# A change to a kernel

A Trainium2 kernel in Tile. Each change is traced through the code before it is run; then its result is given, and at the end why.

## The inputs

From the reference program:

~~~python
D_MODEL = 1024
BATCH = 1
SEQ = 512
DEPTH = 1
CHUNK = 64
Q_BLOCK = 128
SB_HEADS = 8
SB_HEAD_DIM = D_MODEL // SB_HEADS
SB_WIDTH = SB_HEADS * SB_HEAD_DIM
RET_HEADS = 4
RET_KEY_DIM = D_MODEL // RET_HEADS
RET_VAL_DIM = D_MODEL // RET_HEADS
RET_QK_WIDTH = RET_HEADS * RET_KEY_DIM
RET_WIDTH = RET_HEADS * RET_VAL_DIM
ROPE_BASE = 10000.0
EPS = 1e-6
SPLIT_SIZES = (SB_WIDTH, SB_WIDTH, SB_WIDTH, SB_WIDTH,
               RET_QK_WIDTH, RET_QK_WIDTH, RET_WIDTH, RET_WIDTH,
               D_MODEL, D_MODEL)
IN_COLS = sum(SPLIT_SIZES)
SPLIT_POINTS = tuple(int(v) for v in np.cumsum(SPLIT_SIZES)[:-1])
kernel_name = "hybrid_stickbreak_retention_gated_block"
_drawn_inputs = setup_inputs
def setup_inputs(seed: int = 0) -> dict:
    key = jax.random.key(seed)
    ks = jax.random.split(key, 10)
    f32 = jnp.float32
    x = jax.random.normal(ks[0], (BATCH, SEQ, D_MODEL), f32)
    norm_gain = 1.0 + 0.05 * jax.random.normal(ks[1], (DEPTH, D_MODEL), f32)
    w_in = jax.random.normal(ks[2], (DEPTH, D_MODEL, IN_COLS), f32) * D_MODEL ** -0.5
    b_merge = 0.01 * jax.random.normal(ks[3], (DEPTH, 2, D_MODEL), f32)
    sb_q_gain = 1.0 + 0.05 * jax.random.normal(ks[4], (DEPTH, SB_HEAD_DIM), f32)
    sb_k_gain = 1.0 + 0.05 * jax.random.normal(ks[5], (DEPTH, SB_HEAD_DIM), f32)
    ret_out_gain = 1.0 + 0.05 * jax.random.normal(ks[6], (DEPTH, RET_HEADS, RET_VAL_DIM), f32)
    w_branch_sb = jax.random.normal(ks[7], (DEPTH, SB_WIDTH, D_MODEL), f32) * SB_WIDTH ** -0.5
    w_branch_ret = jax.random.normal(ks[8], (DEPTH, RET_WIDTH, D_MODEL), f32) * RET_WIDTH ** -0.5
    w_out = jax.random.normal(ks[9], (DEPTH, D_MODEL, D_MODEL), f32) * D_MODEL ** -0.5
    return {"x": x, "norm_gain": norm_gain, "w_in": w_in, "b_merge": b_merge,
            "sb_q_gain": sb_q_gain, "sb_k_gain": sb_k_gain, "ret_out_gain": ret_out_gain,
            "w_branch_sb": w_branch_sb, "w_branch_ret": w_branch_ret, "w_out": w_out}
def setup_inputs(seed=0):
    import zlib
    import numpy as np
    out = dict(_drawn_inputs(seed))
    spreads = {}
    factors = {'b_merge': 8.0, 'sb_q_gain': 8.0, 'sb_k_gain': 8.0, 'ret_out_gain': 3.656}
    for name, (base, spread) in spreads.items():
        noise = np.random.default_rng([zlib.crc32(name.encode()), seed]).standard_normal(out[name].shape)
        drawn = base * np.exp(spread * noise) if base else spread * noise
        out[name] = __import__('jax').numpy.asarray(drawn.astype(out[name].dtype))
    for name, factor in factors.items():
        out[name] = (out[name] * factor).astype(out[name].dtype)
    return out
~~~

## The kernel

This version passes the check below.

~~~python
from contextlib import ExitStack
import concourse.bass as bass
from concourse import mybir
from concourse.masks import make_identity
from concourse._compat import with_exitstack
F32 = mybir.dt.float32
F32R = mybir.dt.float32r
AF = mybir.ActivationFunctionType
ALU = mybir.AluOpType
P = 128
S = 512
D = 1024
NT = S // P
NK = D // P
SBH = 8
HD = 128
RH = 4
EPS = 1e-6
MASKED = -1e30
C_Q, C_K, C_V, C_G = 0, 1024, 2048, 3072
C_RQ, C_RK, C_RV, C_RG = 4096, 5120, 6144, 7168
C_MA, C_MB = 8192, 9216
V_NG, V_BM, V_QG, V_KG, V_RG, V_N = 0, 8, 24, 25, 26, 34
V_ROOM, M_ROOM = 66, 112
RAW_BUFS = 2
V_BUFS = 14
N_IDLE = 8
W_QK, W_Z, W_W = 8, 1, 1
W_RQ, W_RZ, W_RO, W_RN = 8, 2, 2, 5
class Interleaver:
    def __init__(self):
        self.side = []
        self.wait = 0
    def add(self, gen):
        self.side.append(gen)
    def resume(self):
        try:
            self.wait = next(self.side[0])
        except StopIteration:
            self.side.pop(0)
            self.wait = 0
    def step(self):
        self.wait -= 1
        while self.side and self.wait <= 0:
            self.resume()
    def drain(self, ready):
        while not ready():
            self.resume()
@with_exitstack
def hybrid_block(ctx, tc, x, x_t, vecs, w_in, w_a, w_b, w_o, cos_t, sin_t, decay, out):
    nc = tc.nc
    PSUM = bass.MemoryType.PSUM
    const = ctx.enter_context(tc.tile_pool(name="const", bufs=1))
    wpool = ctx.enter_context(tc.tile_pool(name="wpool", bufs=2))
    big = ctx.enter_context(tc.tile_pool(name="big", bufs=1))
    tmp = ctx.enter_context(tc.tile_pool(name="tmp", bufs=4))
    small = ctx.enter_context(tc.tile_pool(name="small", bufs=3))
    ps_mm = ctx.enter_context(tc.tile_pool(name="ps_mm", bufs=5, space=PSUM))
    ps_a = ctx.enter_context(tc.tile_pool(name="ps_a", bufs=3, space=PSUM))
    work = Interleaver()
    def f32(ap):
        return ap.bitcast(F32)
    def matmul(*a, **k):
        tc.keep_in_program_order(nc.tensor.matmul(*a, **k))
    def transpose(*a):
        tc.keep_in_program_order(nc.tensor.transpose(*a))
    def mm3(ps, a, b, first, last):
        matmul(ps, a[0], b[0], start=first, stop=False)
        matmul(ps, a[0], b[1], start=False, stop=False)
        matmul(ps, a[1], b[0], start=False, stop=last)
    def side_psum(name):
        return ps_a.tile([P, S], F32, tag="a", name=name)
    def T_tile(name, dtype=F32R):
        return big.tile([P, 4, S], dtype, tag="T", bufs=4, name=name)
    def G_tile(name):
        return big.tile([P, S], F32, tag="G", bufs=8, name=name)
    def O_pair(name):
        return [big.tile([P, S], F32R, tag="O", bufs=16, name=f"{name}_{q}") for q in range(2)]
    wT_pair = [const.tile([P, NT, S], F32R, name=f"wT_{q}") for q in range(2)]
    def tmp_tile(name):
        return tmp.tile([P, S], F32, tag="tmp", name=name)
    def split(hi, lo, src):
        nc.scalar.copy(hi, src)
        nc.vector.tensor_sub(lo, src, f32(hi))
    def load(dst, src):
        tc.keep_in_program_order(nc.sync.dma_start(dst, src))
    def load_weights(dst, w, k, n, blocks):
        rows = w[k * P : (k + n) * P, :].rearrange("(a p) c -> p a c", p=P)
        c0, width = blocks[0]
        if len(blocks) == 1:
            load(dst, rows[:, :, c0 : c0 + width])
            return
        step = blocks[1][0] - c0
        for a in range(n):
            src = rows[:, a, c0 - c0 % step : c0 - c0 % step + 2 * step].rearrange("p (b c) -> p b c", b=2)
            load(
                dst[:, a, :].rearrange("p (b c) -> p b c", b=2),
                src[:, :, c0 % step : c0 % step + width],
            )
    zero = const.tile([P, 1], F32, name="zero")
    nc.gpsimd.memset(zero, 0.0)
    warm = const.tile([P, 1], F32, name="warm")
    nc.scalar.activation(warm, zero, AF.Sigmoid)
    vec = const.tile([P, V_ROOM], F32, name="vec")[:, :V_N]
    xT_hi = const.tile([P, NK, S], F32R, name="xT_hi")
    xT_lo = const.tile([P, NK, S], F32R, name="xT_lo")
    def first_loads():
        raws = [wpool.tile([P, 2, S], F32, tag="raw", bufs=RAW_BUFS, name=f"first_raw{k}") for k in range(2)]
        xt = [T_tile(f"xt{hf}", F32) for hf in range(2)]
        for k in range(NK):
            ks = slice(k * P, (k + 1) * P)
            if k < 4:
                load_weights(raws[k // 2][:, k % 2 : k % 2 + 1, :], w_in, k, 1, ((C_Q, 256), (C_K, 256)))
            load(xt[k // 4][:, k % 4, :], x_t[ks, :])
            if k == 0:
                load(vec, vecs)
        for k in range(NK):
            r = xt[k // 4][:, k % 4, :]
            g = vec[:, V_NG + k : V_NG + k + 1]
            nc.scalar.activation(xT_hi[:, k, :], r, AF.Copy, scale=g)
            nc.vector.scalar_tensor_tensor(
                xT_lo[:, k, :], r, g, f32(xT_hi[:, k, :]), op0=ALU.mult, op1=ALU.subtract
            )
        return raws
    first = first_loads()
    idle = const.tile([P, S], mybir.dt.bfloat16, name="idle")
    nc.vector.memset(idle, 0.0)
    pi = side_psum("pi")
    for j in range(N_IDLE):
        matmul(pi, idle[:, :P], idle, start=True, stop=True)
    ident = const.tile([P, P], F32, name="ident")
    make_identity(nc, ident)
    neg_mask = const.tile([P, P], F32, name="neg_mask")
    nc.gpsimd.memset(neg_mask, 0.0)
    nc.gpsimd.affine_select(
        out=neg_mask, in_=neg_mask, pattern=[[-1, P]], base=0, channel_multiplier=1,
        compare_op=ALU.is_gt, fill=MASKED,
    )
    for t in wT_pair:
        nc.vector.tensor_copy(t[:, NT - 1, (NT - 2) * P : (NT - 1) * P], zero.broadcast_to([P, P]))
    m_half = const.tile([P, M_ROOM], F32, name="m_half")[:, :16]
    nc.gpsimd.memset(m_half, -0.5)
    def rsqrt(dst, ssq, n, width):
        t = small.tile([P, 16], F32, tag="ms", name="ms")
        nc.vector.tensor_scalar(t[:, :width], ssq, 1.0 / n, EPS, op0=ALU.mult, op1=ALU.add)
        nc.gpsimd.tensor_tensor(dst, t[:, :width], m_half[:, :width], op=ALU.pow)
    def load_split(name, w, blocks):
        for k in range(0, NK, 2):
            with tc.high_priority():
                if name == "qk0" and k < 4:
                    raw = first[k // 2]
                else:
                    raw = wpool.tile([P, 2, S], F32, tag="raw", bufs=RAW_BUFS, name=f"{name}_raw{k}")
                    load_weights(raw, w, k, 2, blocks)
                hi = wpool.tile([P, 2, S], F32R, tag="whi", name=f"{name}_hi{k}")
                lo = wpool.tile([P, 2, S], F32R, tag="wlo", name=f"{name}_lo{k}")
                if name == "qk0" and k < 4:
                    for j in range(2):
                        nc.vector.tensor_copy(hi[:, j, :], raw[:, j, :])
                        nc.vector.tensor_sub(lo[:, j, :], raw[:, j, :], f32(hi[:, j, :]))
                else:
                    split(hi, lo, raw)
            for j in range(2):
                yield k + j, hi[:, j, :], lo[:, j, :]
    def dense(name, act, w, blocks, rows):
        ps = [ps_mm.tile([P, S], F32, tag="mm", name=f"{name}_ps{j}") for j in range(4)]
        late = []
        for k, hi, lo in load_split(name, w, blocks):
            if name == "fin1" and k >= NK - 2:
                late.append((k, act(k), (hi, lo)))
                continue
            ahi, alo = act(k)
            if name == "qk0" and k < 2:
                for a, b in ((ahi, hi), (ahi, lo), (alo, hi)):
                    for j in range(4):
                        matmul(ps[j], a[:, j * P : (j + 1) * P], b, start=k == 0 and a is ahi and b is hi, stop=False)
                continue
            for j in range(4):
                js = slice(j * P, (j + 1) * P)
                if rows:
                    mm3(ps[j], (ahi[:, js], alo[:, js]), (hi, lo), k == 0, k == NK - 1)
                else:
                    mm3(ps[j], (hi[:, js], lo[:, js]), (ahi, alo), k == 0, k == NK - 1)
                if j % 2 == 1 and not (k == NK - 1 and j == 3):
                    work.step()
        for j in range(4 if late else 0):
            for k, a, b in late:
                mm3(ps[j], [t[:, j * P : (j + 1) * P] for t in a], b, False, k == NK - 1)
        return ps
    def proj(name, blocks, rows):
        return dense(name, lambda k: (xT_hi[:, k, :], xT_lo[:, k, :]), w_in, blocks, rows)
    rx = const.tile([P, NT], F32, name="rx")
    rx2 = const.tile([P, NT], F32, name="rx2")
    rb = const.tile([P, S], F32, name="rb")
    cr = const.tile([P, S], F32, name="cr")
    sr = const.tile([P, S], F32, name="sr")
    def token_norm():
        yield 9
        ssx = small.tile([P, NT], F32, tag="ssx", bufs=1, name="ssx")
        ts = []
        for hf in range(2):
            t = T_tile(f"x{hf}", F32).rearrange("p a s -> p (a s)").rearrange("p (b d) -> p b d", b=2)
            ts.append(t)
            load(t, x[2 * hf * P : (2 * hf + 2) * P, :].rearrange("(b p) d -> p b d", p=P))
        for hf, t in enumerate(ts):
            for j in range(2):
                tb = 2 * hf + j
                s2 = small.tile([P, 2], F32, tag="s2", name="s2")
                sq = tmp.tile([P, S], F32, tag="sq", bufs=1, name="sqx")
                for c in range(2):
                    nc.scalar.activation(sq, t[:, j, c * S : (c + 1) * S], AF.Square, accum_out=s2[:, c : c + 1])
                nc.vector.tensor_add(ssx[:, tb : tb + 1], s2[:, 0:1], s2[:, 1:2])
        rsqrt(rx, ssx, D, NT)
        nc.gpsimd.tensor_mul(rx2, rx, rx)
        yield 1
    def token_norm_rows():
        load(cr, cos_t)
        load(sr, sin_t)
        yield 5
        pr = side_psum("pr")
        for tb in range(NT):
            rc = tmp.tile([P, P], F32, tag="rc", bufs=2, name="rc")
            nc.vector.tensor_copy(rc, rx[:, tb : tb + 1].broadcast_to([P, P]))
            matmul(pr[:, tb * P : (tb + 1) * P], rc, ident, start=True, stop=True)
        nc.vector.tensor_copy(rb, pr)
        nc.gpsimd.tensor_mul(cr, cr, rb)
        nc.gpsimd.tensor_mul(sr, sr, rb)
        yield 1
    qk_parts = {}
    def qk_group(p):
        ps = proj(f"qk{p}", ((C_Q + 256 * p, 256), (C_K + 256 * p, 256)), True)
        ss = small.tile([P, NT, 4], F32, tag="ss", name=f"ss{p}")
        raws = []
        for tb in range(NT):
            raw = tmp.tile([P, 4, P], F32, tag="qraw", bufs=4, name=f"qraw{p}_{tb}")
            nc.scalar.copy(raw, ps[tb].rearrange("p (h d) -> p h d", h=4))
            raws.append(raw)
        for tb in range(NT):
            sq = tmp.tile([P, 4, P], F32, tag="sq", bufs=1, name="sqq")
            nc.scalar.activation(sq, raws[tb], AF.Square)
            nc.vector.reduce_sum(ss[:, tb, :], sq, axis=mybir.AxisListType.X)
        rr = small.tile([P, NT, 4], F32, tag="rr", name=f"rr{p}")
        nc.vector.tensor_mul(ss, ss, rx2.rearrange("p (b o) -> p b o", o=1).broadcast_to([P, NT, 4]))
        rsqrt(rr.rearrange("p b h -> p (b h)"), ss.rearrange("p b h -> p (b h)"), HD, 16)
        nc.gpsimd.tensor_mul(rr, rr, rx.rearrange("p (b o) -> p b o", o=1).broadcast_to([P, NT, 4]))
        for tb in range(NT):
            nc.gpsimd.tensor_tensor(
                raws[tb], raws[tb],
                rr[:, tb, :].rearrange("p (h o) -> p h o", o=1).broadcast_to([P, 4, P]), op=ALU.mult,
            )
        def post():
            hi, lo = T_tile(f"qk_hi{p}"), T_tile(f"qk_lo{p}")
            yield W_QK
            for tb in range(NT):
                pt = side_psum(f"pqk{p}_{tb}").rearrange("p (h d) -> p h d", h=4)
                for j in range(4):
                    transpose(pt[:, j, :], raws[tb][:, j, :], ident)
                ts = slice(tb * P, (tb + 1) * P)
                for c, a in ((V_QG, 0), (V_KG, 2)):
                    g = vec[:, c : c + 1]
                    nc.scalar.activation(hi[:, a : a + 2, ts], pt[:, a : a + 2, :], AF.Copy, scale=g)
                    nc.vector.scalar_tensor_tensor(
                        lo[:, a : a + 2, ts], pt[:, a : a + 2, :], g, f32(hi[:, a : a + 2, ts]),
                        op0=ALU.mult, op1=ALU.subtract,
                    )
                yield 1
            qk_parts[p] = (hi, lo)
        work.add(post())
        if p == 0:
            work.add(token_norm_rows())
    def v_group(name, c0):
        ps = proj(name, ((c0, S),), True)
        got = []
        for sb in range(NT):
            hi = big.tile([P, S], F32R, tag="V", bufs=V_BUFS, name=f"{name}_hi{sb}")
            lo = big.tile([P, S], F32R, tag="V", bufs=V_BUFS, name=f"{name}_lo{sb}")
            r = rx[:, sb : sb + 1]
            nc.scalar.activation(hi, ps[sb], AF.Copy, scale=r)
            nc.vector.scalar_tensor_tensor(lo, ps[sb], r, f32(hi), op0=ALU.mult, op1=ALU.subtract)
            got.append((hi, lo))
        return got
    def silu_group(name, c0):
        ps = proj(name, ((c0, S),), False)
        got = []
        for j in range(4):
            g = G_tile(f"{name}_{j}")
            nc.vector.tensor_mul(g, ps[j], rb)
            got.append(g)
        for j in range(4):
            sg = tmp_tile(f"{name}_s{j}")
            nc.scalar.activation(sg, got[j], AF.Sigmoid)
            nc.vector.tensor_mul(got[j], got[j], sg)
        return got
    def gate_group(name, c0, vb):
        ps = proj(name, ((c0, S),), False)
        got = []
        for j in range(4):
            g = G_tile(f"{name}_{j}")
            nc.vector.tensor_mul(g, ps[j], rb)
            nc.scalar.activation(g, g, AF.Sigmoid, bias=vec[:, vb + j : vb + j + 1])
            got.append(g)
        return got
    sc = HD ** -0.5
    oa = {}
    def attention(heads, ready, v, gates):
        blocks = [(h, b) for h in heads for b in range(NT)]
        beta = {}
        def scores(h, b):
            hi, lo = qk_parts[h // 2]
            a, n = h % 2, (b + 1) * P
            ts = slice(b * P, n)
            z = side_psum(f"z{h}_{b}")
            m = max(n, 256)
            mm3(z[:, :m], (hi[:, a, ts], lo[:, a, ts]), (hi[:, 2 + a, :m], lo[:, 2 + a, :m]), True, True)
            nc.vector.tensor_add(z[:, ts], z[:, ts], neg_mask)
            bt = tmp.tile([P, S], F32, tag="beta", bufs=3, name=f"beta{h}_{b}")
            keep = tmp.tile([P, S], F32, tag="keep", bufs=2, name=f"keep{h}_{b}")
            nc.scalar.activation(keep[:, :n], z[:, :n], AF.Sigmoid, scale=-sc)
            nc.scalar.activation(bt[:, :n], z[:, :n], AF.Sigmoid, scale=sc)
            nc.vector.tensor_tensor_scan(
                keep[:, :n][:, ::-1], keep[:, :n][:, ::-1], zero.broadcast_to([P, n]), 1.0,
                op0=ALU.mult, op1=ALU.add,
            )
            nc.vector.tensor_mul(bt[:, : n - 1], bt[:, : n - 1], keep[:, 1:n])
            beta[h, b] = bt
        def weights(h, b):
            hi, lo = wT_pair
            bt = beta.pop((h, b))
            pw = side_psum(f"pw{h}_{b}").rearrange("p (i t) -> p i t", t=P)
            for i in range(b + 1):
                transpose(pw[:, i, :], bt[:, i * P : (i + 1) * P], ident)
            ts = slice(b * P, (b + 1) * P)
            split(hi[:, : b + 1, ts], lo[:, : b + 1, ts], pw[:, : b + 1, :])
        def values(h):
            hi, lo = wT_pair
            po = side_psum(f"po{h}")
            cs = slice((h % 4) * P, (h % 4 + 1) * P)
            vv = v()
            for i in range(NT):
                t0 = min(i, NT - 2) * P
                mm3(po[:, t0:], (vv[i][0][:, cs], vv[i][1][:, cs]), (hi[:, i, t0:], lo[:, i, t0:]),
                    i == 0, i == NT - 1)
            o = tmp_tile(f"oa{h}")
            nc.vector.tensor_mul(o, po, gates()[h % 4])
            oa[h] = O_pair(f"oa{h}")
            split(oa[h][0], oa[h][1], o)
        for n in range(len(blocks) + 3):
            if n < len(blocks):
                scores(*blocks[n])
                yield W_Z
            if n >= 3 and blocks[n - 3][1] == NT - 1:
                while not ready():
                    yield 1
                values(blocks[n - 3][0])
                yield W_Z
            if 2 <= n < len(blocks) + 2:
                weights(*blocks[n - 2])
                yield W_W
    def rope_group(h):
        banks = proj(f"rqk{h}", ((C_RQ + 256 * h, 256), (C_RK + 256 * h, 256)), False)
        ps = banks[:2]
        hi, lo = T_tile(f"rqk_hi{h}"), T_tile(f"rqk_lo{h}")
        ps[2:] = [big.tile([P, S], F32, tag="O", bufs=16, name=f"rk{h}_{j}") for j in range(2)]
        for j in range(2):
            nc.scalar.copy(ps[2 + j], banks[2 + j])
        for a in range(2):
            t1, t2 = ps[2 * a], ps[2 * a + 1]
            m = [tmp_tile(f"rm{h}_{a}_{j}") for j in range(4)]
            nc.vector.tensor_mul(m[0], t1, cr)
            nc.vector.tensor_mul(m[2], t1, sr)
            nc.vector.tensor_mul(m[1], t2, sr)
            nc.vector.tensor_mul(m[3], t2, cr)
            nc.vector.tensor_sub(m[0], m[0], m[1])
            nc.vector.tensor_add(m[2], m[2], m[3])
            for j in range(2):
                split(hi[:, 2 * a + j, :], lo[:, 2 * a + j, :], m[2 * j])
        return hi, lo
    ob = {}
    def retention(h, qk, v, gates):
        hi, lo = qk
        dec = tmp.tile([P, S], F32, tag="dec", bufs=1, name=f"dec{h}")
        load(dec, decay[h])
        pT = wT_pair
        yield W_RQ
        for i in range(NT):
            n = S - i * P
            z = side_psum(f"rz{h}_{i}")
            ks = slice(i * P, (i + 1) * P)
            t0 = min(i, NT - 2) * P
            for d in range(2):
                mm3(z[:, t0:], (hi[:, 2 + d, ks], lo[:, 2 + d, ks]), (hi[:, d, t0:], lo[:, d, t0:]),
                    d == 0, d == 1)
            pf = tmp_tile(f"pf{h}_{i}")
            nc.vector.tensor_mul(pf[:, :n], z[:, i * P :], dec[:, :n])
            split(pT[0][:, i, i * P :], pT[1][:, i, i * P :], pf[:, :n])
            yield W_RZ
        yield 1
        c0 = (h % 2) * 256
        ss = small.tile([P, NT], F32, tag="rss", name=f"rss{h}")
        raws = []
        while h // 2 not in rv:
            yield 1
        vv = v()
        for b2 in range(2):
            po = side_psum(f"ro{h}_{b2}").rearrange("p (b e) -> p b e", b=2)
            for j in range(2):
                b = 2 * b2 + j
                ts = slice(b * P, (b + 1) * P)
                for i in range(b + 1):
                    mm3(po[:, j, :], (pT[0][:, i, ts], pT[1][:, i, ts]),
                        (vv[i][0][:, c0 : c0 + 256], vv[i][1][:, c0 : c0 + 256]), i == 0, i == b)
            raw = tmp.tile([P, 2, 256], F32, tag="qraw", bufs=4, name=f"roraw{h}_{b2}")
            nc.scalar.copy(raw, po)
            sq = tmp.tile([P, 2, 256], F32, tag="sq", bufs=1, name="sqr")
            nc.scalar.activation(sq, raw, AF.Square)
            nc.vector.reduce_sum(ss[:, 2 * b2 : 2 * b2 + 2], sq, axis=mybir.AxisListType.X)
            raws.append(raw)
            yield W_RO
        rr = small.tile([P, NT], F32, tag="rrr", name=f"rrr{h}")
        rsqrt(rr, ss, 256, NT)
        for b2 in range(2):
            nc.gpsimd.tensor_tensor(
                raws[b2], raws[b2],
                rr[:, 2 * b2 : 2 * b2 + 2].rearrange("p (b o) -> p b o", o=1).broadcast_to([P, 2, 256]), op=ALU.mult,
            )
        yield W_RN
        while h // 2 not in rg:
            yield 1
        for e in range(2):
            pt = side_psum(f"rt{h}_{e}")
            for b in range(NT):
                transpose(pt[:, b * P : (b + 1) * P], raws[b // 2][:, b % 2, e * P : (e + 1) * P], ident)
            o = tmp_tile(f"ob{h}_{e}")
            c = V_RG + 2 * h + e
            nc.vector.scalar_tensor_tensor(
                o, pt, vec[:, c : c + 1], gates()[2 * (h % 2) + e], op0=ALU.mult, op1=ALU.mult
            )
            ob[2 * h + e] = O_pair(f"ob{h}_{e}")
            split(ob[2 * h + e][0], ob[2 * h + e][1], o)
            yield 1
    def branch_act(parts):
        def act(k):
            work.drain(lambda: k in parts)
            return parts[k]
        return act
    v, sg, rv, rg = {}, {}, {}, {}
    work.add(token_norm())
    qk_group(0)
    work.add(attention((0, 1), lambda: 0 in sg, lambda: v[0], lambda: sg[0]))
    v[0] = v_group("v0", C_V)
    sg[0] = silu_group("sg0", C_G)
    qk_group(1)
    work.add(attention((2, 3), lambda: 0 in sg, lambda: v[0], lambda: sg[0]))
    qk_group(2)
    work.add(attention((4, 5), lambda: 1 in sg, lambda: v[1], lambda: sg[1]))
    v[1] = v_group("v1", C_V + S)
    sg[1] = silu_group("sg1", C_G + S)
    qk_group(3)
    work.add(attention((6, 7), lambda: 1 in sg, lambda: v[1], lambda: sg[1]))
    rv[0] = v_group("rv0", C_RV)
    pa = []
    for g in range(2):
        m = gate_group(f"ma{g}", C_MA + S * g, V_BM + 4 * g)
        ps = dense(f"pa{g}", branch_act(oa), w_a, ((S * g, S),), False)
        t = T_tile(f"pa{g}", F32)
        for j in range(4):
            nc.vector.tensor_mul(t[:, j, :], ps[j], m[j])
        pa.append(t)
    def ret(h):
        rq = rope_group(h)
        work.add(retention(h, rq, lambda: rv[h // 2], lambda: rg[h // 2]))
    ret(0)
    rg[0] = silu_group("rg0", C_RG)
    ret(1)
    rv[1] = v_group("rv1", C_RV + S)
    ret(2)
    rg[1] = silu_group("rg1", C_RG + S)
    ret(3)
    mt = []
    xr = {}
    def residual(g):
        yield 13
        for tb in range(NT):
            xr[g, tb] = G_tile(f"xr{g}_{tb}")
            load(xr[g, tb], x[tb * P : (tb + 1) * P, g * S : (g + 1) * S])
    mb = [gate_group(f"mb{g}", C_MB + S * g, V_BM + 8 + 4 * g) for g in range(2)]
    for g in range(2):
        m = mb[g]
        ps = dense(f"pb{g}", branch_act(ob), w_b, ((S * g, S),), False)
        hi, lo = T_tile(f"mg_hi{g}"), T_tile(f"mg_lo{g}")
        for j in range(4):
            t = tmp_tile(f"mg{g}_{j}")
            nc.vector.tensor_mul(t, ps[j], m[j])
            nc.vector.tensor_add(t, t, pa[g][:, j, :])
            split(hi[:, j, :], lo[:, j, :], t)
        mt.append((hi, lo))
        work.add(residual(g))
    for g in range(2):
        ps = dense(f"fin{g}", lambda k: tuple(t[:, k % 4, :] for t in mt[k // 4]), w_o, ((S * g, S),), True)
        queue = nc.scalar if g == 0 else nc.sync
        for tb in range(NT):
            n = S // 2 if g == 1 and tb == NT - 1 else S
            for c in range(0, S, n):
                cs = slice(c, c + n)
                nc.vector.tensor_add(xr[g, tb][:, cs], ps[tb][:, cs], xr[g, tb][:, cs])
                queue.dma_start(out[tb * P : (tb + 1) * P, g * S + c : g * S + c + n], xr[g, tb][:, cs])
_OUT_SHAPE = (1, S, D)
def _tables():
    import numpy as np
    f = np.float32
    inv = f(10000.0) ** (-np.arange(0, 256, 2, dtype=f) / f(256))
    ang = np.arange(S, dtype=f)[:, None] * inv[None, :]
    cos = np.ascontiguousarray(np.cos(ang).T.astype(f))
    sin = np.ascontiguousarray(np.sin(ang).T.astype(f))
    s = np.arange(P)[:, None]
    t = np.arange(S)[None, :]
    seen = (s // 64) <= (t // 64)
    dec = np.zeros((RH, P, S), f)
    for h in range(RH):
        lg = np.log1p(-np.exp2(-5.0 - h))
        dec[h] = np.where(seen, np.exp(lg * np.abs(t - s)) / 16.0, 0.0)
    return cos, sin, dec
def kernel(x, norm_gain, w_in, b_merge, sb_q_gain, sb_k_gain, ret_out_gain, w_branch_sb, w_branch_ret, w_out):
    import numpy as np
    import concourse.bacc as bacc
    import concourse.tile as tile
    from concourse.bass_utils import run_bass_kernel_spmd
    vecs = np.concatenate(
        [
            np.asarray(norm_gain).reshape(NK, P).T,
            np.asarray(b_merge).reshape(2 * NK, P).T,
            np.asarray(sb_q_gain).reshape(1, P).T,
            np.asarray(sb_k_gain).reshape(1, P).T,
            np.asarray(ret_out_gain).reshape(2 * RH, P).T,
        ],
        axis=1,
    )
    cos, sin, dec = _tables()
    arrays = {
        "x": np.asarray(x).reshape(S, D),
        "x_t": np.asarray(x).reshape(S, D).T,
        "vecs": vecs,
        "w_in": np.asarray(w_in).reshape(D, -1),
        "w_a": np.asarray(w_branch_sb).reshape(D, D),
        "w_b": np.asarray(w_branch_ret).reshape(D, D),
        "w_o": np.asarray(w_out).reshape(D, D),
        "cos": cos,
        "sin": sin,
        "decay": dec,
    }
    arrays = {f"in_{n}": np.ascontiguousarray(a) for n, a in arrays.items()}
    nc = bacc.Bacc("TRN2", target_bir_lowering=False, num_devices=1, dynamic_dma_scratch_size=1024)
    args = [nc.dram_tensor(n, a.shape, mybir.dt.from_np(a.dtype), kind="ExternalInput").ap() for n, a in arrays.items()]
    args.append(nc.dram_tensor("out_y", (S, D), F32, kind="ExternalOutput").ap())
    with tile.TileContext(nc) as tc:
        hybrid_block(tc, *args)
    r = run_bass_kernel_spmd(nc, [arrays], core_ids=[0])
    return r.results[0]["out_y"].reshape(_OUT_SHAPE)
~~~

## The check

Each version is built for the chip and then run in the instruction-level simulator with its race detector on. The run must end, and the outputs must be finite and agree with the reference within bounds. A version can fail by a data race, a semaphore race, a deadlock, NaN or inf, wrong values, a read of memory that it has not written, or a refusal by the build. The simulator fills memory that was never written with NaN and refuses most reads of bytes that still belong to an earlier tile. Tile gives a tile its slot at its first write; tiles of one tag take their slots in the order in which the code first writes them, while other ready work may be reordered; a deadlock over slots is found when the kernel is built.

## Change 1, to the kernel above

~~~diff
--- before.py
+++ after.py
@@ -20,10 +20,11 @@
 C_Q, C_K, C_V, C_G = 0, 1024, 2048, 3072
 C_RQ, C_RK, C_RV, C_RG = 4096, 5120, 6144, 7168
 C_MA, C_MB = 8192, 9216
+B11, B12, B21, B22 = range(4)
+H = S // 2
 V_NG, V_BM, V_QG, V_KG, V_RG, V_N = 0, 8, 24, 25, 26, 34
 V_ROOM, M_ROOM = 66, 112
 RAW_BUFS = 2
-V_BUFS = 14
 N_IDLE = 8
 W_QK, W_Z, W_W = 8, 1, 1
 W_RQ, W_RZ, W_RO, W_RN = 8, 2, 2, 5
@@ -47,7 +48,7 @@
         while not ready():
             self.resume()
 @with_exitstack
-def hybrid_block(ctx, tc, x, x_t, vecs, w_in, w_a, w_b, w_o, cos_t, sin_t, decay, out):
+def hybrid_block(ctx, tc, x, x_t, vecs, w_in, w_rv, w_a, w_b, w_o, cos_t, sin_t, decay, out):
     nc = tc.nc
     PSUM = bass.MemoryType.PSUM
     const = ctx.enter_context(tc.tile_pool(name="const", bufs=1))
@@ -74,8 +75,15 @@
         return big.tile([P, 4, S], dtype, tag="T", bufs=4, name=name)
     def G_tile(name):
         return big.tile([P, S], F32, tag="G", bufs=8, name=name)
+    def O_tile(name):
+        return big.tile([P, 2, S], F32R, tag="O", bufs=8, name=name)
     def O_pair(name):
-        return [big.tile([P, S], F32R, tag="O", bufs=16, name=f"{name}_{q}") for q in range(2)]
+        t = O_tile(name)
+        return [t[:, q, :] for q in range(2)]
+    def V_tile(name, dtype=F32R):
+        return big.tile([P, 4, S], dtype, tag="V", bufs=4, name=name)
+    def bk_tile(name, dtype=F32):
+        return tmp.tile([P, 2, S], dtype, tag="bk", bufs=3, name=name)
     wT_pair = [const.tile([P, NT, S], F32R, name=f"wT_{q}") for q in range(2)]
     def tmp_tile(name):
         return tmp.tile([P, S], F32, tag="tmp", name=name)
@@ -123,7 +131,7 @@
             )
         return raws
     first = first_loads()
-    idle = const.tile([P, S], mybir.dt.bfloat16, name="idle")
+    idle = tmp.tile([P, 2 * S], mybir.dt.bfloat16, tag="tmp", name="idle")[:, :S]
     nc.vector.memset(idle, 0.0)
     pi = side_psum("pi")
     for j in range(N_IDLE):
@@ -206,7 +214,7 @@
             for j in range(2):
                 tb = 2 * hf + j
                 s2 = small.tile([P, 2], F32, tag="s2", name="s2")
-                sq = tmp.tile([P, S], F32, tag="sq", bufs=1, name="sqx")
+                sq = tmp_tile("sqx")
                 for c in range(2):
                     nc.scalar.activation(sq, t[:, j, c * S : (c + 1) * S], AF.Square, accum_out=s2[:, c : c + 1])
                 nc.vector.tensor_add(ssx[:, tb : tb + 1], s2[:, 0:1], s2[:, 1:2])
@@ -219,7 +227,7 @@
         yield 5
         pr = side_psum("pr")
         for tb in range(NT):
-            rc = tmp.tile([P, P], F32, tag="rc", bufs=2, name="rc")
+            rc = tmp_tile("rc")[:, :P]
             nc.vector.tensor_copy(rc, rx[:, tb : tb + 1].broadcast_to([P, P]))
             matmul(pr[:, tb * P : (tb + 1) * P], rc, ident, start=True, stop=True)
         nc.vector.tensor_copy(rb, pr)
@@ -236,7 +244,7 @@
             nc.scalar.copy(raw, ps[tb].rearrange("p (h d) -> p h d", h=4))
             raws.append(raw)
         for tb in range(NT):
-            sq = tmp.tile([P, 4, P], F32, tag="sq", bufs=1, name="sqq")
+            sq = tmp_tile("sqq").rearrange("p (h d) -> p h d", h=4)
             nc.scalar.activation(sq, raws[tb], AF.Square)
             nc.vector.reduce_sum(ss[:, tb, :], sq, axis=mybir.AxisListType.X)
         rr = small.tile([P, NT, 4], F32, tag="rr", name=f"rr{p}")
@@ -270,15 +278,137 @@
             work.add(token_norm_rows())
     def v_group(name, c0):
         ps = proj(name, ((c0, S),), True)
-        got = []
+        hi, lo = V_tile(f"{name}_hi"), V_tile(f"{name}_lo")
         for sb in range(NT):
-            hi = big.tile([P, S], F32R, tag="V", bufs=V_BUFS, name=f"{name}_hi{sb}")
-            lo = big.tile([P, S], F32R, tag="V", bufs=V_BUFS, name=f"{name}_lo{sb}")
-            r = rx[:, sb : sb + 1]
-            nc.scalar.activation(hi, ps[sb], AF.Copy, scale=r)
-            nc.vector.scalar_tensor_tensor(lo, ps[sb], r, f32(hi), op0=ALU.mult, op1=ALU.subtract)
-            got.append((hi, lo))
-        return got
+            v_rows(hi, lo, sb, ps[sb])
+        return [(hi[:, sb, :], lo[:, sb, :]) for sb in range(NT)]
+    def v_rows(hi, lo, sb, src):
+        r = rx[:, sb : sb + 1]
+        nc.scalar.activation(hi[:, sb, :], src, AF.Copy, scale=r)
+        nc.vector.scalar_tensor_tensor(lo[:, sb, :], src, r, f32(hi[:, sb, :]), op0=ALU.mult, op1=ALU.subtract)
+    def quarter(w, q):
+        return w[q].rearrange("p (k c) -> p k c", k=4)
+    def add_from(dst, src):
+        nc.gpsimd.dma_start(dst, src, accum_op=ALU.add)
+    def halves(t):
+        return t[:, :, :H], t[:, :, H:]
+    sums = {}
+    def token_sums():
+        xt = [V_tile(f"xs{hf}", F32) for hf in range(2)]
+        for hf in range(2):
+            load(xt[hf], x_t[4 * hf * P : 4 * (hf + 1) * P, :].rearrange("(k p) t -> p k t", p=P))
+        for hf in range(2):
+            for k in range(4):
+                r = xt[hf][:, k, :]
+                nc.scalar.activation(r, r, AF.Copy, scale=vec[:, V_NG + 4 * hf + k : V_NG + 4 * hf + k + 1])
+        (x11, x21), (x12, x22) = halves(xt[0]), halves(xt[1])
+        def made(name, t):
+            hi, lo = (O_tile(f"{name}_{q}").rearrange("p a (b t) -> p (a b) t", b=2) for q in ("hi", "lo"))
+            split(hi, lo, t)
+            sums[name] = (hi, lo)
+        nc.gpsimd.tensor_sub(x22, x21, x22)
+        made("s1", x22)
+        nc.gpsimd.tensor_sub(x21, x11, x21)
+        made("s3", x21)
+        nc.gpsimd.tensor_sub(x22, x22, x11)
+        made("s2", x22)
+        nc.gpsimd.tensor_add(x12, x12, x22)
+        made("n4", x12)
+    def quarter_sums(name, w):
+        n = [0]
+        def pair():
+            n[0] += 1
+            if n[0] % 3 == 1:
+                return bk_tile(f"{name}_bhi{n[0]}", F32R), bk_tile(f"{name}_blo{n[0]}", F32R)
+            return [
+                wpool.tile([P, 2, S], F32R, tag=f"w{q}", name=f"{name}_{q}{n[0]}") for q in ("hi", "lo")
+            ]
+        def part(t, h):
+            return t[:, 2 * h : 2 * h + 2, :]
+        def made(src):
+            hi, lo = pair()
+            split(hi, lo, src)
+            return hi, lo
+        with tc.high_priority():
+            X, Z = T_tile(f"{name}_x", F32), T_tile(f"{name}_z", F32)
+            for h in range(2):
+                load(part(X, h), part(quarter(w, B11), h))
+        for h in range(2):
+            with tc.high_priority():
+                got = made(part(X, h))
+                add_from(part(X, h), part(quarter(w, B12), h))
+            yield got
+        for h in range(2):
+            with tc.high_priority():
+                raw = wpool.tile([P, 2, S], F32, tag="raw", bufs=RAW_BUFS, name=f"{name}_raw{h}")
+                load(raw, part(quarter(w, B21), h))
+                got = made(raw)
+                load(part(Z, h), part(quarter(w, B22), h))
+            yield got
+        for q in (B22, None, B21, None, None):
+            for h in range(2):
+                with tc.high_priority():
+                    t = X if q is not None else Z
+                    if n[0] >= 12:
+                        t = X
+                    got = made(part(t, h))
+                    if q is not None:
+                        add_from(part(X, h), part(quarter(w, q), h))
+                    elif n[0] < 9:
+                        add_from(part(Z, h), part(quarter(w, B12), h))
+                yield got
+    def product(ps, left, pieces, first):
+        for h in range(2):
+            hi, lo = next(pieces)
+            for j in range(2):
+                js = slice(j * P, (j + 1) * P)
+                for i in range(2):
+                    k = 2 * h + i
+                    a, b = (t[:, k, js] for t in left), (hi[:, i, :], lo[:, i, :])
+                    ahi, alo = a
+                    for n, (u, v) in enumerate(((ahi, b[0]), (ahi, b[1]), (alo, b[0]))):
+                        matmul(
+                            ps[j], u, v, start=first and k == n == 0, stop=k == 3 and n == 2,
+                            skip_group_check=True,
+                        )
+                work.step()
+    def strassen(name, w, left, put):
+        def banks(n):
+            return [ps_mm.tile([P, S], F32, tag="mm", name=f"{name}_{n}{j}") for j in range(2)]
+        pieces = quarter_sums(name, w)
+        y = banks("y")
+        for n, a in ((1, "x11"), (2, "x12"), (5, "s1"), (3, "n4"), (6, "s2"), (7, "s3"), (4, "x22")):
+            ps = y if n in (1, 6, 7, 4) else banks(f"p{n}")
+            product(ps, left(a), pieces, n in (1, 2, 3, 5))
+            put(n, ps)
+    def tokens(a):
+        if a in sums:
+            return sums[a]
+        i, j = int(a[1]) - 1, int(a[2]) - 1
+        return [t[:, 4 * j : 4 * j + 4, i * H : (i + 1) * H] for t in (xT_hi, xT_lo)]
+    def v_groups(name, w):
+        hi = [V_tile(f"{name}{g}_hi") for g in range(2)]
+        lo = [V_tile(f"{name}{g}_lo") for g in range(2)]
+        def put(n, ps):
+            for j in range(2):
+                with tc.high_priority():
+                    if n in (1, 5, 3):
+                        g, sb = {1: (0, j), 5: (1, 2 + j), 3: (1, j)}[n]
+                        nc.scalar.copy(f32(lo[g][:, sb, :]), ps[j])
+                    elif n == 2:
+                        c = f32(lo[0][:, j, :])
+                        nc.vector.tensor_add(c, ps[j], c)
+                    elif n in (6, 7):
+                        c = f32(lo[1][:, j + 2 * (n == 7), :])
+                        nc.vector.tensor_sub(c, c, ps[j])
+            for j in range(2):
+                if n == 4:
+                    v_rows(hi[0], lo[0], 2 + j, ps[j])
+                elif n in (2, 6, 7):
+                    g, sb = {2: (0, j), 6: (1, j), 7: (1, 2 + j)}[n]
+                    v_rows(hi[g], lo[g], sb, f32(lo[g][:, sb, :]))
+        strassen(name, w, tokens, put)
+        return [[(hi[g][:, sb, :], lo[g][:, sb, :]) for sb in range(NT)] for g in range(2)]
     def silu_group(name, c0):
         ps = proj(name, ((c0, S),), False)
         got = []
@@ -313,8 +443,8 @@
             m = max(n, 256)
             mm3(z[:, :m], (hi[:, a, ts], lo[:, a, ts]), (hi[:, 2 + a, :m], lo[:, 2 + a, :m]), True, True)
             nc.vector.tensor_add(z[:, ts], z[:, ts], neg_mask)
-            bt = tmp.tile([P, S], F32, tag="beta", bufs=3, name=f"beta{h}_{b}")
-            keep = tmp.tile([P, S], F32, tag="keep", bufs=2, name=f"keep{h}_{b}")
+            bk = bk_tile(f"beta{h}_{b}")
+            bt, keep = bk[:, 0, :], bk[:, 1, :]
             nc.scalar.activation(keep[:, :n], z[:, :n], AF.Sigmoid, scale=-sc)
             nc.scalar.activation(bt[:, :n], z[:, :n], AF.Sigmoid, scale=sc)
             nc.vector.tensor_tensor_scan(
@@ -356,11 +486,12 @@
             if 2 <= n < len(blocks) + 2:
                 weights(*blocks[n - 2])
                 yield W_W
-    def rope_group(h):
+    def rope_group(h, ready):
         banks = proj(f"rqk{h}", ((C_RQ + 256 * h, 256), (C_RK + 256 * h, 256)), False)
+        work.drain(ready)
         ps = banks[:2]
         hi, lo = T_tile(f"rqk_hi{h}"), T_tile(f"rqk_lo{h}")
-        ps[2:] = [big.tile([P, S], F32, tag="O", bufs=16, name=f"rk{h}_{j}") for j in range(2)]
+        ps[2:] = [tmp.tile([P, S], F32, tag="qraw", bufs=4, name=f"rk{h}_{j}") for j in range(2)]
         for j in range(2):
             nc.scalar.copy(ps[2 + j], banks[2 + j])
         for a in range(2):
@@ -378,7 +509,7 @@
     ob = {}
     def retention(h, qk, v, gates):
         hi, lo = qk
-        dec = tmp.tile([P, S], F32, tag="dec", bufs=1, name=f"dec{h}")
+        dec = bk_tile(f"dec{h}")[:, 0, :]
         load(dec, decay[h])
         pT = wT_pair
         yield W_RQ
@@ -411,7 +542,7 @@
                         (vv[i][0][:, c0 : c0 + 256], vv[i][1][:, c0 : c0 + 256]), i == 0, i == b)
             raw = tmp.tile([P, 2, 256], F32, tag="qraw", bufs=4, name=f"roraw{h}_{b2}")
             nc.scalar.copy(raw, po)
-            sq = tmp.tile([P, 2, 256], F32, tag="sq", bufs=1, name="sqr")
+            sq = tmp_tile("sqr").rearrange("p (b e) -> p b e", b=2)
             nc.scalar.activation(sq, raw, AF.Square)
             nc.vector.reduce_sum(ss[:, 2 * b2 : 2 * b2 + 2], sq, axis=mybir.AxisListType.X)
             raws.append(raw)
@@ -457,22 +588,23 @@
     sg[1] = silu_group("sg1", C_G + S)
     qk_group(3)
     work.add(attention((6, 7), lambda: 1 in sg, lambda: v[1], lambda: sg[1]))
-    rv[0] = v_group("rv0", C_RV)
+    def ret(h, ready=lambda: True):
+        rq = rope_group(h, ready)
+        work.add(retention(h, rq, lambda: rv[h // 2], lambda: rg[h // 2]))
     pa = []
     for g in range(2):
         m = gate_group(f"ma{g}", C_MA + S * g, V_BM + 4 * g)
+        if g == 0:
+            ret(0, lambda: 5 in oa)
         ps = dense(f"pa{g}", branch_act(oa), w_a, ((S * g, S),), False)
         t = T_tile(f"pa{g}", F32)
         for j in range(4):
             nc.vector.tensor_mul(t[:, j, :], ps[j], m[j])
         pa.append(t)
-    def ret(h):
-        rq = rope_group(h)
-        work.add(retention(h, rq, lambda: rv[h // 2], lambda: rg[h // 2]))
-    ret(0)
+    token_sums()
     rg[0] = silu_group("rg0", C_RG)
+    rv[0], rv[1] = v_groups("rv", w_rv)
     ret(1)
-    rv[1] = v_group("rv1", C_RV + S)
     ret(2)
     rg[1] = silu_group("rg1", C_RG + S)
     ret(3)
@@ -535,12 +667,21 @@
         ],
         axis=1,
     )
+    def quarters(w):
+        return np.stack(
+            [
+                w[i : i + S, j : j + S].reshape(4, P, S).transpose(1, 0, 2).reshape(P, 4 * S)
+                for i in (0, S)
+                for j in (0, S)
+            ]
+        )
     cos, sin, dec = _tables()
     arrays = {
         "x": np.asarray(x).reshape(S, D),
         "x_t": np.asarray(x).reshape(S, D).T,
         "vecs": vecs,
         "w_in": np.asarray(w_in).reshape(D, -1),
+        "w_rv": quarters(np.asarray(w_in).reshape(D, -1)[:, C_RV : C_RV + D]),
         "w_a": np.asarray(w_branch_sb).reshape(D, D),
         "w_b": np.asarray(w_branch_ret).reshape(D, D),
         "w_o": np.asarray(w_out).reshape(D, D),
@@ -549,7 +690,7 @@
         "decay": dec,
     }
     arrays = {f"in_{n}": np.ascontiguousarray(a) for n, a in arrays.items()}
-    nc = bacc.Bacc("TRN2", target_bir_lowering=False, num_devices=1, dynamic_dma_scratch_size=1024)
+    nc = bacc.Bacc("TRN2", target_bir_lowering=False, num_devices=1, dynamic_dma_scratch_size=2048)
     args = [nc.dram_tensor(n, a.shape, mybir.dt.from_np(a.dtype), kind="ExternalInput").ap() for n, a in arrays.items()]
     args.append(nc.dram_tensor("out_y", (S, D), F32, kind="ExternalOutput").ap())
     with tile.TileContext(nc) as tc:
~~~

### Trace

1. The diff, hunk by hunk.
- Constants: adds `B11..B22 = 0..3` and `H = 256`, and drops `V_BUFS`.
- Signature: adds `w_rv`.
- Tags: O becomes 8 slots of [P,2,S], V becomes 4 of [P,4,S], and a new tag bk has 3 of [P,2,S].
- `idle`, `sqx`, `rc`, `sqq`, `sqr` move to tag tmp. Beta, keep and dec move to bk.
- `v_group` writes two V tiles through `v_rows`.
- New: `token_sums`, `quarter_sums`, `product`, `strassen`, `tokens`, `v_groups`.
- `rope_group` gains a drain and puts rk in qraw.
- Order: `ret(0)` moves into the pa loop; `token_sums` and `v_groups` replace `rv0` and `rv1`.
- Host: adds `quarters` and `w_rv`; scratch goes from 1024 to 2048.

2. Does SBUF still fit? Per partition in bytes:
- const: wT 16384, xT 32768, rb/cr/sr 6144, ident and neg_mask 1024, vec 264, m_half 448, the rest about 40. Total 57072.
- wpool: 3 tags × 2 × 4096 = 24576.
- big: T 32768, G 16384, O 32768, V 32768. Total 114688.
- tmp: tmp 8192, qraw 8192, bk 12288. Total 28672.
- small: about 712.

The sum is 225720, plus at most a few hundred bytes of padding. The limit is 229376 − 2048 = 227328, so it fits. Against the old version V adds 4096, while idle, sq and rc give back 1024 + 2048 + 1024; only the scratch grows.

3. Do T's 4 slots deadlock? At `ret(0, lambda: 5 in oa)` the holders are qk2 and qk3, hi and lo each. All reads of qk2 are emitted by the end of the drain up to head 5, freeing two slots for rqk0. The pa0 tile comes after `branch_act(oa)` has found heads 6 and 7 in `oa`, so qk3 is free. Holders are then rqk0 ×2, pa0 and pa1. `X, Z = T_tile(...)` need rqk0's slots. Retention 0 is next in the side queue; its scores need about 8 + 4·2 steps, and ma1, pa1 and rg0 each give about 15. The reads of rqk0 are emitted before X is loaded, which settles it.

4. Do V and O turn over? The xs tiles take V slots after v0 (heads 0–3) and v1 (heads 4–7) are finished, since all heads are emitted by then. The four `v_groups` tiles take v's other slots and, for the rest, the xs slots, whose reads are all emitted in `token_sums`. The four sums take 8 O slots after the oa readers in pa1. The ob pairs come only after `while h // 2 not in rv`, hence after all products have been emitted. Both orders are acyclic.

5. Does bk suffice? `pair()` takes two bk tiles at n = 1, 4, 7, 10, 13, and dec0 holds at most one: three in all. The others use whi/wlo, two slots each, as before.

6. PSUM banks: y takes 2, p2 2, p5 2, out of 5. p5's second bank waits for p2's readers in `put(2)`, which precedes it in the code. Bank y is read between products and then accumulated with `start=False`; the Trainium skill (PSUM) states that VectorE and ScalarE accesses leave the written-bits alone and that a matmul without the first flag adds where they are set. Each y[j] is its own bank, so no other group's start clears it. The reads in `put` are ordered against the next matmul by tile dependencies.

7. Are the operands legal? `accum_op=ALU.add` is issued from GpSimd, as the DMA page demands for accumulation, fp32 to fp32. The accumulations into one part are separated by the splits that read it between them. GpSimd's subtractions touch only SBUF. `quarters` yields [4,128,2048], and `quarter` makes it [128,4,512], with row k·128+p of the quarter at [p,k]; this matches xs's "(k p) t". All new tiles are written before they are read: X, Z, raw and xs by loads, lo by `nc.scalar.copy`.

8. Which right operands come out of `quarter_sums`? Walk n[0]:
- Product 1 (n 0→2): X = B11, then X += B12.
- Product 2 (2→4): raw = B21; Z is loaded with B22.
- Product 5 (4→6): X = B11+B12, then += B22.
- Product 3 (6→8): Z = B22; `n[0] < 9` holds on both trips, so Z += B12.
- Product 6 (8→10): X = B11+B12+B22, then += B21.
- Product 7 (10→12): the check sees 10 and then 11, so t = Z = B12+B22.
- Product 4 (12→14): t = X = the sum of all four.

9. Which left operands? `halves(xt[0])` gives x11 and x21 (token halves, first features); `halves(xt[1])` gives x12 and x22. In place: s1 = A21−A22, s3 = A11−A21, s2 = s1−A11, n4 = A12+s2. `made` splits each before the next overwrite.

10. Does y give the lower-left block? P1+P6 = (A21−A22)(B11+B12+B22) − A11(B12+B22). Adding P7 leaves A21·B11 − A22(B11+B12+B22). Adding P4 leaves A21·B11 + A22·B21. That is C21, stored by `v_rows(hi[0], lo[0], 2 + j, ps[j])`, correctly. C11 = P1+P2 goes to group 0, rows 0 and 1, also correctly.

11. C22 goes to group 1, rows 2 and 3: lo holds P5, then `tensor_sub(c, c, ps[j])` at n = 7 gives P5 − (P1+P6+P7) = (A21−A22)(B11+B12) − A21·B11 + A22(B11+B12+B22) = A21·B12 + A22·B22. Correct.

12. C12 goes to group 1, rows 0 and 1: lo is copied at n = 3 from ps, then at n = 6 becomes P3 − (P1+P6). Is P5 in that ps? The line is `ps = y if n in (1, 6, 7, 4) else banks(f"p{n}")`, so n = 3 gets fresh banks, and `n in (1, 2, 3, 5)` starts them anew. `put` sends P5 only to row `2 + j`. Expanding: P3 − P1 − P6 = A12·B22 + A11·B12 − (A21−A22)(B11+B12). The true block is A11·B12 + A12·B22, so P5 is missing. A scalar test confirms it: with only A21 = B12 = 1, P6 = 1 and P3 = 0, so the code stores −1 where 0 is due.

13. Does the error reach the output? `rv[1]` rows sb = 0 and 1 are values of retention heads 2 and 3, for the first 256 tokens. The extra term is as large as the values themselves, mixing other tokens' projections. The normalisation in `retention` rescales rows but cannot remove it; `w_b`, the gate and `w_o` carry it to `out`. All terms are finite, so no NaN arises.

14. Weighing: slots, space, banks and operand rules close on the printed lines. The missing P5 in the upper-right block is certain on every schedule and finite, and reaches every later row because early keys feed all queries. The forecast is wrong values; a refusal or slot cycle unseen in the printed lines is the remaining alternative.

Verdict before the run: it gives wrong values (chance of passing: 3 in 100).

### Result

The version deadlocked.

~~~text
DeadlockException: Deadlock detected!
Tile mb1_2_4630 (needed by I-4631, InstTensorTensor from kernel.py::429) is waiting for a slot of tag 'G' of pool 'big' (bufs=8); all of that tag's slots are held by mb0_0_4428, mb0_1_4431, mb0_2_4434, mb0_3_4437, mb1_0_4624, mb1_1_4627, rg1_2_4011, rg1_3_4013.
Tile pb0_hi4_4745 (needed by I-4747, InstTensorCopy from kernel.py::91) is waiting for a slot of tag 'whi' of pool 'wpool' (bufs=2); all of that tag's slots are held by pb0_hi0_4642, pb0_hi2_4705.
Tile pb1_raw0_4839 (needed by I-4840, InstDMACopy from kernel.py::94) is waiting for a slot of tag 'raw' of pool 'wpool' (bufs=2); all of that tag's slots are held by pb0_raw4_4743, pb0_raw6_4783.
Tile pb0_ps3_4639 (needed by I-4682, InstMatmult from kernel.py::65) is waiting for a slot of tag 'mm' of pool 'ps_mm' (bufs=5); all of that tag's slots are held by mb1_ps2_4442, mb1_ps3_4443, pb0_ps0_4636, pb0_ps1_4637, pb0_ps2_4638.
If the tiles on a line above must be live at the same time, raise bufs= for their tag or give some of them another tag.
  line 696, in kernel: with tile.TileContext(nc) as tc:
~~~

## Trying a fix

The mb1_2 line names G's eight holders: mb0's four, mb1_0, mb1_1, rg1_2, rg1_3. The last two wait for retention 3's gate reads, emitted only in pb0's drain. TensorE keeps program order, and pb0_ps3 waits for mb1_ps2 or mb1_ps3, which mb1_2 and mb1_3 must read: a cycle. A retention lasts 28 steps and reads its gates at 26 and 27. After `ret(1)`, the change drops rv1's 15 steps; recounted, retention 3 stands near 18 when mb1's tiles are written. The pb0_hi4 and pb1_raw0 lines follow. A drain after mb1's projection puts both reads ahead of those tiles, whatever the count. The finite fault of step 12 would remain, so product 3 also accumulates in P5's banks.

~~~diff
--- before.py
+++ after.py
@@ -379,6 +379,7 @@
         y = banks("y")
         for n, a in ((1, "x11"), (2, "x12"), (5, "s1"), (3, "n4"), (6, "s2"), (7, "s3"), (4, "x22")):
-            ps = y if n in (1, 6, 7, 4) else banks(f"p{n}")
-            product(ps, left(a), pieces, n in (1, 2, 3, 5))
+            if n != 3:
+                ps = y if n in (1, 6, 7, 4) else banks(f"p{n}")
+            product(ps, left(a), pieces, n in (1, 2, 5))
             put(n, ps)
     def tokens(a):
@@ -422,6 +423,7 @@
             nc.vector.tensor_mul(got[j], got[j], sg)
         return got
-    def gate_group(name, c0, vb):
+    def gate_group(name, c0, vb, ready=lambda: True):
         ps = proj(name, ((c0, S),), False)
+        work.drain(ready)
         got = []
         for j in range(4):
@@ -616,5 +618,5 @@
             xr[g, tb] = G_tile(f"xr{g}_{tb}")
             load(xr[g, tb], x[tb * P : (tb + 1) * P, g * S : (g + 1) * S])
-    mb = [gate_group(f"mb{g}", C_MB + S * g, V_BM + 8 + 4 * g) for g in range(2)]
+    mb = [gate_group(f"mb{g}", C_MB + S * g, V_BM + 8 + 4 * g, lambda: g == 0 or 7 in ob) for g in range(2)]
     for g in range(2):
         m = mb[g]
~~~

Once `7 in ob` holds, all of retention 3's gate reads precede mb1_2, so rg1_2 and rg1_3 can be released. The drained work uses ps_a, not mm, and pb0 finds ob complete. No tile is added. Product 3 adds to P5 after its copy has been read, giving P5 + P3 − (P1 + P6) for the upper-right block. The remaining risk is a later slot cycle or a value fault that the build failure hid. Chance of passing: 85 in 100.

The patched version was refused by the build.

~~~text
DOES NOT COMPILE: [INTERNAL_ERROR] [NCC_INLA001] Unhandled exception with message: === BIR verification failed ===
Reason: Instruction output is consumed by FP32r matmult I-3391 but is not rounded to FP32r
Instruction: I-3136
Opcode: TensorCopy
Instruction Source: (TensorCopy: I-3136)Source Kernel "kernel:"File "kernel.py",line 398
Output index: 0
Argument AP:
Access Pattern: [[2048,128],[1,512]]
Offset: 0
Memory Location: {rv0_lo_3094}@SB<0,133088>(128x8192)#Internal DebugInfo: <rv0_lo_3094||[128, 4, 512]>
[cut]
~~~

### A second try, on top of the first

The first fault is gone: the run passed the slot stage, so the drain held. A fault that the deadlock hid now shows. The build names offset 0 of `rv0_lo` and a TensorCopy, which `nc.scalar.copy(f32(lo[g][:, sb, :]), ps[j])` makes at product 1. It writes unrounded F32 into an F32R tile. `v_rows` later overwrites that row rounded, but the check evidently still pairs the earlier write with matmul I-3391, likely retention 0's; the message is cut. The other copies and the in-place adds and subtractions repeat the slip. Running sums need F32 tiles that no matmul reads. G has four free slots there: rg0 holds four and ma1 is spent. Of six sums, at most four are live, since product 2 ends product 1's pair before product 3.

~~~diff
--- before.py
+++ after.py
@@ -391,4 +391,5 @@
         hi = [V_tile(f"{name}{g}_hi") for g in range(2)]
         lo = [V_tile(f"{name}{g}_lo") for g in range(2)]
+        held = {}
         def put(n, ps):
             for j in range(2):
@@ -396,10 +397,11 @@
                     if n in (1, 5, 3):
                         g, sb = {1: (0, j), 5: (1, 2 + j), 3: (1, j)}[n]
-                        nc.scalar.copy(f32(lo[g][:, sb, :]), ps[j])
+                        held[g, sb] = G_tile(f"{name}_c{n}{j}")
+                        nc.scalar.copy(held[g, sb], ps[j])
                     elif n == 2:
-                        c = f32(lo[0][:, j, :])
+                        c = held[0, j]
                         nc.vector.tensor_add(c, ps[j], c)
                     elif n in (6, 7):
-                        c = f32(lo[1][:, j + 2 * (n == 7), :])
+                        c = held[1, j + 2 * (n == 7)]
                         nc.vector.tensor_sub(c, c, ps[j])
             for j in range(2):
@@ -408,5 +410,5 @@
                 elif n in (2, 6, 7):
                     g, sb = {2: (0, j), 6: (1, j), 7: (1, 2 + j)}[n]
-                    v_rows(hi[g], lo[g], sb, f32(lo[g][:, sb, :]))
+                    v_rows(hi[g], lo[g], sb, held[g, sb])
         strassen(name, w, tokens, put)
         return [[(hi[g][:, sb, :], lo[g][:, sb, :]) for sb in range(NT)] for g in range(2)]
~~~

Every write into the four value tiles now comes from `v_rows`, whose outputs are F32R, so the refusal has no writer left. G gains no slot: four from rg0 plus four sums make eight, and all sums end before rg1's tiles. The arithmetic is unchanged, with P5 included. What may remain is another fault that only the later build stages or the simulator reach, such as in the accumulating loads. Chance of passing: 84 in 100.

The patched version passed the check.

The pass bears out the whole patched version, which was not run on a chip; no run tested a hunk alone. It cures the slot cycle, the missing P5 and the refused F32 writes. The drain gives up some interleaving of retention 3 with pb0's matmuls; the waits such as `W_RQ` are another place to mend. That I-3391 belongs to retention 0 was a guess at lines not shown. The first try also says that retention 3's gate reads are emitted only in pb0's drain. By the step count they are emitted by pb0's eighth and ninth `work.step()` calls, at k = 3 and k = 4, before `act(6)` could drain anything. They still stand behind the k = 0 matmul that waits for pb0_ps3, so the cycle is the same.

## Why change 1 failed

A slot frees only after its tile's last access, here a read, and `keep_in_program_order` binds that reader's transposes behind matmuls already emitted. Both follow from the code and the first message. Before the change, the dense group between `ret(1)` and `ret(2)` put the gate reads ahead of mb1's tiles.

The second message gives its own rule: a TensorCopy into a tile that an FP32r matmul consumes needs rounded output, and here the later rewrite by `v_rows` did not satisfy the check. The second try meets that build rule; it does not mend a wrong value, since the matmuls come after `v_rows` in the code and read the rows that it had written in F32R.

On a chip. The build stops while the instructions are being ordered, so no program exists and nothing reaches a chip.

The trace in hindsight. No step followed the slots of tag G; step 2 only counted its bytes. Steps 3 to 5 covered T, V, O and bk, and step 14 then said "slots, space, banks and operand rules close".

The moved lines showed it: nothing stands between `ret(1)` and `ret(2)` any more. In the passing kernel, counting from `rg0`, retention 3 starts at step 91 and reads its gates at 117 and 118, within the 120 steps ending at mb1. That margin was only two steps.

Step 7 asked whether the running sums in lo were written before they were read, not in which dtype. The `f32(lo[g][:, sb, :])` views put unrounded values into tiles made as F32R, and the build refused them once the deadlock was gone.

Step 12's missing P5 follows from the printed arithmetic, but was never run alone, since the build stopped first. The patched version lacks that fault: product 3 adds onto P5's banks. Ranking it first was wrong, since a build-time deadlock precedes any value.

To carry over. When a change moves or removes dense groups that advance interleaved side work, recount the steps until each side generator's last read of a shared tag, including tags the diff leaves untouched, and compare with where that tag's next tiles are first written. Check also the dtype of every write into a tile that an FP32r matmul reads, even one that is later overwritten.
